# A change to a kernel

A Trainium2 kernel in Tile for eight cores. Each change is traced through the code before it is run; then its result is given, and at the end why.

## The inputs

From the reference program:

~~~python
D_MODEL = 2048
BATCH = 1
SEQ = 256
DEPTH = 2
N_META = 16
EPS = 1e-6
NEG = -1e30
ATT_BLOCK = 128
SWA_HEADS = 16
SWA_KV_HEADS = 4
SWA_HEAD_DIM = 64
SWA_WINDOW = 128
MLA_HEADS = 16
MLA_Q_RANK = 512
MLA_KV_RANK = 256
MLA_NOPE_DIM = 64
MLA_ROPE_DIM = 32
MLA_V_DIM = 64
ROPE_THETA = 10000.0
REC_EXPAND = 128
REC_HEADS = D_MODEL // REC_EXPAND
REC_VDIM = D_MODEL // REC_HEADS
REC_CHUNK = 64
D_FF = 5632
CONV_WIDTH = 3
N_ATT_LAYERS = (DEPTH + 1) // 2
N_REC_LAYERS = DEPTH // 2
SWA_Q = SWA_HEADS * SWA_HEAD_DIM
SWA_KV = SWA_KV_HEADS * SWA_HEAD_DIM
ATT_IN = SWA_Q + 2 * SWA_KV + MLA_Q_RANK + MLA_KV_RANK + MLA_ROPE_DIM
ATT_OUT = SWA_Q + MLA_HEADS * MLA_V_DIM
REC_K = REC_HEADS * REC_EXPAND
REC_V = REC_HEADS * REC_VDIM
REC_IN = 2 * REC_K + 2 * REC_V
kernel_name = 'hybrid_swa_mla_hgrn2_convffn_meta'
_drawn_inputs = setup_float32
def setup_float32(seed: int = 0) -> dict:
    key = jax.random.key(0)
    ks = jax.random.split(key, 24)
    f32 = jnp.float32
    def w(k, shape, fan_in):
        return jax.random.normal(k, shape, f32) * (fan_in ** -0.5)
    def gain(k, shape):
        return 1.0 + 0.02 * jax.random.normal(k, shape, f32)
    NA, NR = N_ATT_LAYERS, N_REC_LAYERS
    return {
        'x': jax.random.normal(ks[0], (BATCH, SEQ, D_MODEL), f32),
        'meta_tokens': jax.random.normal(ks[1], (N_META, D_MODEL), f32),
        'mix_norm': gain(ks[2], (DEPTH, D_MODEL)),
        'ffn_norm': gain(ks[3], (DEPTH, D_MODEL)),
        'final_norm': gain(ks[4], (D_MODEL,)),
        'att_w_in': w(ks[5], (NA, D_MODEL, ATT_IN), D_MODEL),
        'att_sinks': 0.5 * jax.random.normal(ks[6], (NA, SWA_HEADS), f32),
        'mla_q_norm': gain(ks[7], (NA, MLA_Q_RANK)),
        'mla_w_uq': w(ks[8], (NA, MLA_Q_RANK, MLA_HEADS * (MLA_NOPE_DIM + MLA_ROPE_DIM)), MLA_Q_RANK),
        'mla_kv_norm': gain(ks[9], (NA, MLA_KV_RANK)),
        'mla_w_ukv': w(ks[10], (NA, MLA_KV_RANK, MLA_HEADS * (MLA_NOPE_DIM + MLA_V_DIM)), MLA_KV_RANK),
        'att_w_out': w(ks[11], (NA, ATT_OUT, D_MODEL), ATT_OUT),
        'rec_w_in': w(ks[12], (NR, D_MODEL, REC_IN), D_MODEL),
        'rec_lower_bounds': jax.random.normal(ks[13], (NR, REC_K), f32),
        'rec_out_norm': gain(ks[14], (NR, REC_VDIM)),
        'rec_w_out': w(ks[15], (NR, REC_V, D_MODEL), REC_V),
        'ffn_w_up': w(ks[16], (DEPTH, D_MODEL, D_FF), D_MODEL),
        'ffn_w_gate': w(ks[17], (DEPTH, D_MODEL, D_FF), D_MODEL),
        'ffn_conv_w': w(ks[18], (DEPTH, CONV_WIDTH, D_FF), CONV_WIDTH),
        'ffn_conv_b': 0.01 * jax.random.normal(ks[19], (DEPTH, D_FF), f32),
        'ffn_w_down': w(ks[20], (DEPTH, D_FF, D_MODEL), D_FF),
    }
def setup_float32(seed=0):
    import zlib
    import numpy as np
    out = dict(_drawn_inputs(seed))
    spreads = {}
    factors = {'mix_norm': 3.524,
     'final_norm': 8.204,
     'att_sinks': 64.0,
     'mla_q_norm': 8.0,
     'mla_kv_norm': 8.0,
     'rec_out_norm': 18.172,
     'ffn_conv_b': 39.971,
     'ffn_norm': 8.0}
    for name, (base, spread) in spreads.items():
        noise = np.random.default_rng([zlib.crc32(name.encode()), seed]).standard_normal(out[name].shape)
        drawn = base * np.exp(spread * noise) if base else spread * noise
        out[name] = jnp.asarray(drawn.astype(out[name].dtype))
    for name, factor in factors.items():
        out[name] = (out[name] * factor).astype(out[name].dtype)
    return out
def setup_inputs():
    return {k: jnp.asarray(v).astype(jnp.bfloat16) for k, v in setup_float32(0).items()}
~~~

## The kernel

This version passes the check below. Parts that the changes do not touch are left out, as marked.

~~~python
import numpy as np
import ml_dtypes
import concourse.bass as bass
from concourse import mybir
A = mybir.AluOpType
F = mybir.ActivationFunctionType
X = mybir.AxisListType.X
BF, F16, F32, I32 = mybir.dt.bfloat16, mybir.dt.float16, mybir.dt.float32, mybir.dt.int32
CORES = ("core_a", "core_b", "hbm")
EPS = 1e-6
D = 2048
# ... lines 12 to 19 stand in the diff
        "x": (None, None, CORES),
        "meta_tokens": (None, CORES),
        "mix_norm": (None, CORES),
        "ffn_norm": (None, CORES),
        "final_norm": (CORES,),
        "att_w_in": (None, CORES, None),
# ... lines 26 to 38 left out
def _consts16():
# ... lines 40 to 49 left out
    swa = np.where((d >= 0) & (d < 128), 0.0, -60000.0)
    mla = np.where(d >= 0, 0.0, -60000.0)
    for nm, m in (("swa", swa), ("mla", mla)):
# ... lines 53 to 64 left out
def _consts32():
# ... lines 66 to 68 left out
    sn = np.concatenate([-sin, sin], 0)
# ... lines 70 to 77 left out
def _pack(parts, dt):
    off, cols, o = {}, [], 0
    for n, a in parts.items():
        off[n] = (o, a.shape[1])
        cols.append(a)
        o += a.shape[1]
    return np.ascontiguousarray(np.concatenate(cols, 1).astype(dt)), off
def kernel(tc, ins, outs):
    nc = tc.nc
    V, S, P, T = nc.vector, nc.scalar, nc.gpsimd, nc.tensor
    out = outs[0]
    G = [list(range(8))]
# ... lines 90 to 99 stand in the diff
    pe = early.__enter__()
    pz = tc.sbuf_pool(name="s1p", bufs=1)
    pz_ = pz
    pz = pz.__enter__()
    def mm():
        return pm.tile([128, 512], F32, name="mm", tag="mm")
# ... lines 106 to 121 stand in the diff
    b16, ob = _pack(pk16b, np.float16)
    rot, selm = _consts32()
    dA, dB = nc.inline_tensor(a16, name="c16a"), nc.inline_tensor(b16, name="c16b")
    dR, dS = nc.inline_tensor(rot, name="crot"), nc.inline_tensor(selm, name="csel")
    dbf = nc.inline_tensor(np.eye(128).astype(ml_dtypes.bfloat16), name="cbf")
    xA = pz.tile([72, 2, 256], BF, name="xA")
    xB = pz.tile([128, 256], BF, name="xB")
    identb = pp.tile([128, 128], BF, name="identb")
    graw = pz.tile([5, 256], BF, name="graw")
    w1 = [pz.tile([128, 2336], BF, name=f"w1{c}") for c in range(2)]
    t16a = pp.tile([128, a16.shape[1]], F16, name="t16a")
    t16b = pp.tile([128, b16.shape[1]], F16, name="t16b")
    rott = pe.tile([128, 544], F32, name="rott")
    sel = pe.tile([16, 256], F32, name="sel")
    lraw = pe.tile([128, 1], BF, name="lraw")
    sraw = pe.tile([128, 2], BF, name="sraw")
    wuq_raw = pe.tile([128, 4, 192], BF, name="wuq_raw")
# ... lines 139 to 145 stand in the diff
    nc.scalar.dma_start(out=identb[:], in_=dbf[:, :])
# ... lines 147 to 155 stand in the diff
        ld(out=lraw[16 * a:16 * a + 16, :], in_=ins[src][0].rearrange("(q a) -> a q", a=w)[a % 4].rearrange("(q o) -> q o", o=1))
    ld(out=rott[64:128, :], in_=dR[:, :])
    ld(out=sel[:], in_=dS[:, :])
    ld(out=sraw[:], in_=ins["att_sinks"][0:1, :].broadcast_to([128, 2]))
    ld(out=t16b[:], in_=dB[:, :])
    ld(out=wuq_raw[:], in_=ins["mla_w_uq"][0].rearrange("(p a) n -> p a n", a=4))
    ld(out=wukv[:], in_=ins["mla_w_ukv"][0].rearrange("(p a) n -> p a n", a=2))
    ld(out=cwraw[0:6, :], in_=ins["ffn_conv_w"].rearrange("l i p -> (l i) p"))
    ld(out=cwraw[6:8, :], in_=ins["ffn_conv_b"][:, :])
    ld(out=oraw[:], in_=ins["rec_out_norm"].rearrange("a p -> p a"))
# ... lines 166 to 171 stand in the diff
    P.memset(onesb[:], 1.0)
    P.memset(ones16[:], 1.0)
    P.memset(ones32[:], 1.0)
    for k, v in enumerate((EPS, EPS / (YS * YS), CLAMP)):
        P.memset(cst[:, k:k + 1], v)
    eps1, epsy, clamp = (cst[:, k:k + 1] for k in range(3))
    gains = pp.tile([128, 2, 5], F32, name="gains")
    gsc = pp.tile([128, 2, 5], F32, name="gsc")
# ... lines 180 to 190 left out
    wuq = pe.tile([128, 4, 2, 128], BF, name="wuq")
    wukk = pe.tile([128, 2, 128], BF, name="wukk")
# ... lines 193 to 204 left out
        ps = tp(BF)
# ... lines 206 to 210 left out
    N = [h[1] for h in HALVES]
# ... lines 212 to 218 left out
    og = [[sh(pp, [128, 8, N[i]], F16, f"og{i}_{k}") for k in range(2)] for i in range(2)]
    actg = [[sh(pp, [128, 8 if j < 5 else 4, N[i]], F16, f"act{i}_{j}") for j in range(6)] for i in range(2)]
    zd = [[sh(pe, [128, 8, N[i]], F16, f"zd{i}_{k}") for k in range(3)] for i in range(2)]
    latg = [sh(pe, [128, 6, N[i]], F16, f"latg{i}") for i in range(2)]
# ... lines 223 to 225 left out
    with tc.collective(replica_groups=G, shared_outs=[t[:] for t in shared], sems=NSEM) as cc:
        nsem = [0]
        def send(dst, src, acq, **how):
            sem = cc.sems[nsem[0]]
            nsem[0] += 1
            inc = cc.remote_dma_broadcast_einops(dst, src, remote_sem=sem, **how)
# ... lines 232 to 235 left out
        def rows_to_rstd(i, g8, scale, eps, name, lo=0):
# ... lines 237 to 242 left out
        def sigmoid(dst, x, t):
            S.activation(t, x, F.Relu, bias=clamp[0:dst.shape[0], :])
            S.activation(t, t, F.Exp, bias=clamp[0:dst.shape[0], :], scale=-1.0)
            S.activation(t, t, F.Ln, bias=1.0)
            S.activation(dst, t, F.Exp, scale=-1.0)
        def send_ss(pool, i, sq, k, lo=0):
            n = N[i] - lo
            ps = tp()
            for c in range(2):
                T.matmul(ps[0:1, 0:n], onesb[:, 0:1], sq[:, c, :], start=c == 0, stop=c == 1)
# ... lines 253 to 259 stand in the diff
            for c in range(2):
                for k, (q0, qn) in enumerate(tiles):
                    src = xA[:, k, 128 * c:128 * c + 128] if i == 0 else xB[:, 128 * c:128 * c + 128]
                    T.transpose(pv[:, c, q0 - t0:q0 - t0 + qn], src, identb[0:qn, 0:qn])
            h1 = pz.tile([128, 2, n], F16, name=f"h1{i}")
            for c in range(2):
                V.tensor_scalar(h1[:, c, :], pv[:, c, :], gains[:, c, 0:1], None, A.mult)
# ... lines 267 to 273 stand in the diff
            zr = pz.tile([128, n], F16, name=f"zr{i}")
            def group(lts, evict):
                ps = mm()
                for k, lt in enumerate(lts):
                    for c in range(2):
                        T.matmul(ps[:, k * n:k * n + n], lt(c), h1[:, c, :], start=c == 0, stop=c == 1)
                evict(ps[:, 0:len(lts) * n].rearrange("p (k t) -> p k t", t=n))
            def lat(a):
                o, w = (1536, 4) if a < 4 else (2048, 2)
                return lambda c: w1[c][:, o + a % 4:o + 128 * w:w]
            if i == 0:
                for c in range(2):
                    V.tensor_copy(wkv[c][:].rearrange("p (j s d) -> p j s d", j=4, s=2),
# ... lines 287 to 292 stand in the diff
            V.tensor_copy(zr[96:128, :], ps[96:128, 0:n])
            send(zd[i][2][0:96], zl[:], zd[i][2][:], rearrange="R (S q) a t -> S (a q) R t", sizes={"q": 16})
            for j0 in range(0, 4, 2):
                def ev(p, j0=j0):
                    for s2 in range(2):
                        dst = zkv[:].rearrange("p (j s) t -> p j s t", s=2)[:, j0:j0 + 2, s2, :]
# ... lines 299 to 309 stand in the diff
            for c in range(2):
                h = hs[i][:, c, lo:]
                if scale == 1.0:
# ... lines 313 to 316 left out
            sq = pp.tile([128, 2, n], BF, name="sq", tag=f"sq{i}")
            S.activation(sq[:], hs[i][:, :, lo:], F.Square)
            return y, sq
# ... lines 320 to 329 stand in the diff
            for c in range(2):
# ... lines 331 to 353 stand in the diff
        abuf = [pp.tile([128, 274], F16, name=f"abuf{j}") for j in range(6)]
        for j in range(6):
            P.memset(abuf[j][:, 0:2], 0.0)
        def ffn_up(l, i, ssk):
            lo = 14 if l == 1 and i == 0 else 0
            t0, nl = HALVES[i][0] + lo, N[i] - lo
            la = 2 if lo else 0
            n = nl - la
            r16 = rows_to_rstd(i, ssg[i][ssk], 1.0 / (D * YS * YS), epsy, f"r16_{l}{i}", lo)
            hv = hview(i, lo)
# ... lines 364 to 371 stand in the diff
                        T.matmul(dst, wf(k), hv[:, k // 2, k % 2, la:], start=k == 0, stop=k == 15)
                if j < 5:
                    def col(s_):
                        if j < 2:
                            return lambda k: wa[l][k // 8][:, k % 8, s_, 128 * j:128 * j + 128]
                        o = 512 * s_ + 128 * (j - 2)
                        return lambda k: wb[l][k // 4][:, k % 4, o:o + 128]
                    gate, up = ps[:, 0:nl], ps[:, 256:256 + n]
                    run(gate, col(1))
                    run(up, col(0), la)
                else:
                    run(ps[:, 0:nl], lambda k: wb[l][k // 4][:, k % 4, 384:512])
                    gate, up = ps[64:128, 0:nl], ps[0:64, la:nl]
                rg = r16[0:m, :] if j < 5 else r16[64:128, :]
                a = abuf[j]
# ... lines 387 to 393 stand in the diff
                V.scalar_tensor_tensor(c1[0:m, :], a[0:m, 1 + b0:1 + b0 + n], tap(1), c1[0:m, :], A.mult, A.add)
                V.scalar_tensor_tensor(c1[0:m, :], a[0:m, b0:b0 + n], tap(0), c1[0:m, :], A.mult, A.add)
                V.tensor_tensor(w[0:m, :], w[0:m, :], c1[0:m, :], A.mult)
                sg = pp.tile([128, n], F32, name="sg", tag="sg", bufs=3)
                sigmoid(sg[0:m, :], c1[0:m, :], c1[0:m, :])
                ac = pp.tile([128, n], F16, name="ac", tag="ac", bufs=6)
                V.tensor_tensor(ac[0:m, :], w[0:m, :], sg[0:m, :], A.mult)
                dst = actg[i][j][:, :, 0:n]
# ... lines 402 to 405 left out
        def ffn_down(l, i, gi, ssk):
            lo = 16 if l == 1 and i == 0 else 0
            n = N[i] - lo
            pss = [mm(), mm()]
            for c in range(2):
                for j in range(6):
                    nr = 8 if j < 5 else 4
                    for r in range(nr):
                        T.matmul(pss[c][:, 0:n], wdn[l][j][:, r, 128 * c:128 * c + 128], actg[i][j][:, r, 0:n],
# ... lines 415 to 444 stand in the diff
        vs = pt_.tile([128, 3, 64], F16, name="vs")
        vm = pt_.tile([128, 3, 128], F16, name="vm")
        qm = [[pt_.tile([128, N[i]], F16, name=f"qm{i}{h}") for h in range(2)] for i in range(2)]
        km = [pt_.tile([128, 272], F16, name=f"km{h}") for h in range(2)]
        def redsum(dst, src, rows, lhsT):
            for r in range(8):
                T.matmul(dst, lhsT, src[rows, r, :], start=r == 0, stop=r == 7)
# ... lines 452 to 457 stand in the diff
            c32t = pt_.tile([128, n], F32, name=f"c32{i}")
            V.tensor_tensor(c32t[0:96, :], psl[0:96, 0:n], rstd[0:96, :], A.mult)
            lsq = pt_.tile([128, n], F16, name=f"lsq{i}")
            cg = pt_.tile([128, n], F16, name=f"cg{i}")
# ... lines 462 to 480 stand in the diff
                    T.matmul(psr[64:96, s_ * n:s_ * n + n], C16[w][96:128, :], zd[i][2][96:128, r, :],
                             start=r == 0, stop=r == 7, tile_position=(96, 64))
            ra = pt_.tile([128, n], F32, name=f"ra{i}")
            rb = pt_.tile([128, n], F32, name=f"rb{i}")
            V.tensor_tensor(ra[64:96, :], psr[64:96, 0:n], rott[64:96, t0:t0 + n], A.mult)
            V.tensor_tensor(rb[64:96, :], psr[64:96, n:2 * n], rott[64:96, 272 + t0:272 + t0 + n], A.mult)
# ... lines 487 to 533 stand in the diff
                    S.activation(es[0:qn, h:c:2], nm_[0:qn, h:c:2], F.Exp, bias=sink[0:qn, h:h + 1])
# ... lines 535 to 549 stand in the diff
            ptv = pst[:, 0:nkt * 2 * n].rearrange("p (k h q) -> p k h q", k=nkt, h=2)
            for kt in range(nkt):
                k0, kn = KT[kt]
                for h in range(2):
                    for k in range(nq):
                        T.transpose(ptv[0:kn, kt, h, qn * k:qn * k + qn], pw[:, k, h, k0:k0 + kn], id16[0:qn, 0:qn])
# ... lines 556 to 561 stand in the diff
                    T.matmul(pob[64 * h:64 * h + 64, 0:n], vals(h, kt, kn), PT[0:kn, kt, h, :], start=kt == 0, stop=kt == nkt - 1)
# ... lines 563 to 573 stand in the diff
            c = len(tiles)
            ps = tp()
            for s_ in range(2):
                T.matmul(ps[:, s_ * n:s_ * n + n], sel[:, 128 * s_:128 * s_ + 128], lssg[i][:], start=True, stop=True)
            rq = pt_.tile([128, 2, n], F32, name=f"rqk{i}")
            rms(rq[:], ps[:, 0:2 * n].rearrange("p (s t) -> p s t", s=2), 1.0, eps1)
            ps = tp()
            for k, (q0, _) in enumerate(tiles):
# ... lines 582 to 636 stand in the diff
        ffn_load_up(1)
        ffn_down(0, 0, 1, 2)
        ffn_down(0, 1, 1, 2)
        ffn_load_down(1)
        RT = (((0, 16), (16, 128)), ((0, 128),))
        q16 = [pr.tile([128, 2, N[i]], F16, name=f"q16_{i}") for i in range(2)]
        k16 = [pr.tile([128, 2, N[i]], F16, name=f"k16_{i}") for i in range(2)]
        Fd = [pr.tile([128, 2, N[i]], F32, name=f"Fd{i}") for i in range(2)]
# ... lines 645 to 654 left out
        def rec_in(i, ssk):
            n = N[i]
            r16 = rows_to_rstd(i, ssg[i][ssk], 1.0 / (D * YS * YS), epsy, f"rr_{i}")
            rb = r16[:].rearrange("p (o t) -> p o t", o=1).broadcast_to([128, 2, n])
            for s_ in (1, 0, 2, 3):
# ... lines 660 to 664 left out
                pv = ps[:, 0:2 * n].rearrange("p (h t) -> p h t", h=2)
                if s_ == 2:
                    V.tensor_tensor(iT[i][:], pv, rb, A.mult)
                    for h in range(2):
                        pz = tp(F16)
# ... lines 670 to 682 left out
        def rec_core(i):
            n = N[i]
            b0 = 16 if i == 0 else 0
            lv = tp()[:, 0:384].rearrange("p (l h t) -> p l h t", l=6, h=2)
            l0 = tp()[0:16, 0:160].rearrange("p (l h t) -> p l h t", l=5, h=2) if i == 0 else None
            A_ = am[i]
# ... lines 689 to 696 left out
                return pr.tile([128, 2, n], F16, name="X", tag=f"X{i}", bufs=3)
            diag(0, q16[i], k16[i])
            Fi, Gi = Fd[i], Gd[i]
            for li, hh in enumerate((1, 2, 4, 8, 16, 32, 64)):
                lo = 0 if hh <= 8 else b0
# ... lines 702 to 704 left out
                Xt = xtile()
# ... lines 706 to 711 left out
                if hh <= 16:
                    diag(li + 1, Xt, Xt)
                    if i == 0 and hh == 8:
                        t0_ = pr.tile([16, 5, 2, 16], F16, name="t0_")
                        V.tensor_tensor(t0_[:], l0, lev[0:16, 0:5, :, 0:16].broadcast_to([16, 5, 2, 16]), A.mult)
                        a0 = pr.tile([16, 2, 16], F32, name="a0")
                        V.tensor_reduce(a0[:], t0_[:].rearrange("p l h t -> p h t l"), X, A.add)
# ... lines 719 to 731 stand in the diff
            V.tensor_reduce(al[:], tl[:].rearrange("p l h t -> p h t l"), X, A.add)
            for b in range(4):
                c = slice(32 * b, 32 * b + 32)
                (S.copy if b % 2 else V.tensor_copy)(A_[c, :, c], al[c, :, :])
            Xt = xtile()
            cross = []
            if i == 0:
                V.tensor_tensor(Xt[:, :, 16:144], q16[0][:, :, 16:144], Fi[:, :, 16:144], A.mult)
                V.tensor_tensor(Xt[:, :, 0:16], k16[0][:, :, 0:16], Gi[:, :, 0:16], A.mult)
                cross.append((Xt, 0, 16, 16, 0))
                V.tensor_tensor(kA[:, :, 0:16], Xt[:, :, 0:16], Fi[:, :, 143:144].broadcast_to([128, 2, 16]), A.mult)
                V.tensor_tensor(kA[:, :, 16:144], k16[0][:, :, 16:144], Gi[:, :, 16:144], A.mult)
# ... lines 744 to 756 stand in the diff
                if i == 0:
                    T.matmul(po[:, h * n:h * n + 16], vr[0:16, h, 0, :], am0[:, h, :], start=True, stop=True)
                dst = po[:, h * n + b0:h * n + b0 + 128]
                for z, (vi, sn, a) in enumerate(cm):
                    T.matmul(dst, vr[0:sn, h, vi, :], a[0:sn, h, :], start=z == 0, stop=False)
                T.matmul(dst, vr[:, h, 2 * i + (1 if i == 0 else 0), :], A_[:, h, :], start=False, stop=True)
            lo = 14 if i == 0 else 0
            w = n - lo
            pov = po[:, 0:2 * n].rearrange("p (h t) -> p h t", h=2)[:, :, lo:]
            sq = pr.tile([128, 2, w], BF, name="osq", tag=f"osq{i}")
            S.activation(sq[:], pov, F.Square)
            ps = tp()
            T.matmul(ps[:, 0:2 * w], onesb[:], sq[:].rearrange("p h t -> p (h t)"), start=True, stop=True)
            gr = pr.tile([128, 2, w], F32, name="gr", tag=f"gr{i}")
            rms(gr[:], ps[:, 0:2 * w].rearrange("p (h t) -> p h t", h=2), 1.0 / 128, eps1)
            V.scalar_tensor_tensor(gr[:], gr[:], ogain[:], sgg[i][:, :, lo:], A.mult, A.mult)
            oo = pr.tile([128, 2, w], F16, name="oo", tag=f"oo{i}")
            for h in range(2):
                V.tensor_tensor(oo[:, h, :], pov[:, h, :], gr[:, h, :], A.mult)
# ... lines 776 to 785 stand in the diff
        rec_proj(1)
        ffn_up(1, 1, 3)
        def final(i, y):
            lo = N[i] - 128
            ps = tp(F16)
            for c in range(2):
                T.transpose(ps[:, 128 * c:128 * c + 128], y[:, c, :], id16)
# ... lines 793 to 801 left out
            for k in range(2):
                r_ = slice(4 * k, 4 * k + 4)
                if k:
                    S.mul(ob_[:, r_, :], gv[:, r_, :], rc[:])
                else:
                    V.tensor_scalar(ob_[:, r_, :], gv[:, r_, :], rc[:], None, A.mult)
                nc.sync.dma_start(out=out[0, 128 * i:128 * i + 128, 1024 * k:1024 * k + 1024].rearrange("t (r f) -> t r f", r=4),
# ... lines 809 to 815 stand in the diff
~~~

## The check

Each version is built for the chip and then run in the instruction-level simulator with its race detector on. The run must end, and the outputs must be finite and agree with the reference within bounds. A version can fail by a data race, a semaphore race, a deadlock, NaN or inf, wrong values, a read of memory that it has not written, or a refusal by the build. The simulator fills memory that was never written with NaN and refuses most reads of bytes that still belong to an earlier tile. Tile gives a tile its slot at its first write; tiles of one tag take their slots in the order in which the code first writes them, while other ready work may be reordered; a deadlock over slots is found when the kernel is built.

## Change 1, to the kernel above

~~~diff
--- before.py
+++ after.py
@@ -12,8 +12,8 @@
 HALVES = ((0, 144, ((0, 72), (72, 72))), (144, 128, ((144, 128),)))
 KT = ((0, 72), (72, 72), (144, 128))
 YS = 16.0
-DEPTH = 3
 AS = 64.0
+WARM = 44
 CLAMP = 40.0
 def input_shard_spec():
     return {
@@ -90,10 +90,8 @@
     pid = nc.sync.partition_id()
     persist = tc.sbuf_pool(name="persist", bufs=1)
     pp = persist.__enter__()
-    psmm = tc.psum_pool(name="psmm", bufs=4)
+    psmm = tc.psum_pool(name="psmm", bufs=6)
     pm = psmm.__enter__()
-    psatt = tc.psum_pool(name="psatt", bufs=1)
-    pa = psatt.__enter__()
     pstp = tc.psum_pool(name="pstp", bufs=2)
     pt = pstp.__enter__()
     early = tc.sbuf_pool(name="early", bufs=1)
@@ -106,16 +104,24 @@
     def tp(dt=F32):
         return pt.tile([128, 512 if dt == F32 else 1024], dt, name="tp", tag="tp")
     wdmas = []
-    def wload(dst, src):
-        d = nc.sync.dma_start(out=dst, in_=src)
-        if len(wdmas) >= DEPTH:
+    ld = nc.sync.dma_start
+    def wload(dst, src, depth=3, after=None):
+        d = ld(out=dst, in_=src)
+        dep = after if after is not None else wdmas[-depth].ins if len(wdmas) >= depth else None
+        if dep is not None:
             tc.add_manual_dep(
-                d.ins, wdmas[-DEPTH].ins.name,
+                d.ins, dep.name,
                 mybir.DependencyInfo(mybir.DependencyClass.Sync, mybir.DependencyReason.DATA),
                 reason="keep the DMA queues shallow for the exchanges",
             )
         wdmas.append(d)
         return d
+    def queue_after(ins, other):
+        tc.add_manual_dep(
+            ins.ins, other.ins.name,
+            mybir.DependencyInfo(mybir.DependencyClass.NoSync, mybir.DependencyReason.DATA),
+            reason="its data comes late",
+        )
     S.preload_act_table_set("natural_log_exp_and_others")
     pk16a, pk16b = _consts16()
     a16, oa = _pack(pk16a, np.float16)
@@ -139,7 +145,6 @@
     wukv = pe.tile([128, 2, 256], BF, name="wukv")
     cwraw = pe.tile([8, 704], BF, name="cwraw")
     oraw = pp.tile([128, 1], BF, name="oraw")
-    ld = nc.sync.dma_start
     ld(out=xA[0:16, 0, :], in_=ins["meta_tokens"][:, :])
     ld(out=xA[16:72, 0, :], in_=ins["x"][0, 0:56, :])
     ld(out=xA[:, 1, :], in_=ins["x"][0, 56:128, :])
@@ -147,9 +152,9 @@
     nc.scalar.dma_start(out=graw[0:2, :], in_=ins["mix_norm"][:, :])
     nc.scalar.dma_start(out=graw[2:4, :], in_=ins["ffn_norm"][:, :])
     nc.scalar.dma_start(out=graw[4:5, :], in_=ins["final_norm"].rearrange("(o p) -> o p", o=1))
+    ld(out=xB[:], in_=ins["x"][0, 128:256, :])
     for c in range(2):
-        wload(w1[c][:], ins["att_w_in"][0, 128 * c:128 * c + 128, :])
-    ld(out=xB[:], in_=ins["x"][0, 128:256, :])
+        ld(out=w1[c][:], in_=ins["att_w_in"][0, 128 * c:128 * c + 128, :])
     ld(out=t16a[:], in_=dA[:, :])
     for a in range(6):
         src, w = ("mla_q_norm", 4) if a < 4 else ("mla_kv_norm", 2)
@@ -166,6 +171,11 @@
     C16 = {n: t16a[:, o:o + w] for n, (o, w) in oa.items()} | {n: t16b[:, o:o + w] for n, (o, w) in ob.items()}
     id16 = C16["ident"]
     onesb = pp.tile([128, 128], BF, name="onesb")
+    warm = pz.tile([128, 128], BF, name="warm")
+    P.memset(warm[:], 0.0)
+    wps = mm()
+    for _ in range(WARM):
+        T.matmul(wps[:, 0:128], warm[:], warm[:], start=True, stop=True)
     ones16 = pp.tile([128, 64], F16, name="ones16")
     ones32 = pp.tile([8, 128], F32, name="ones32")
     cst = pp.tile([128, 3], F32, name="cst")
@@ -253,7 +263,8 @@
             row = pool.tile([1, n], F32, name="ssrow", tag=f"ssrow{i}", bufs=2)
             V.tensor_copy(row[:], ps[0:1, 0:n])
             send(ssg[i][k][:, lo:], row[:], ssg[i][k][:], repeat="R p t -> S (R p) t")
-        def s1(i):
+        s1st = {}
+        def s1a(i):
             t0, n, tiles = HALVES[i]
             ps = tp(BF)
             pv = ps[:, 0:2 * n].rearrange("p (c t) -> p c t", c=2)
@@ -267,7 +278,10 @@
             S.copy(hs[i][:], pv)
             sq = pz.tile([128, 2, n], BF, name=f"sq1{i}")
             S.activation(sq[:], pv, F.Square)
-            send_ss(pz, i, sq, 0)
+            s1st[i] = h1, sq
+        def s1b(i):
+            t0, n, tiles = HALVES[i]
+            h1, sq = s1st[i]
             zq = pz.tile([128, 8, n], F16, name=f"zq{i}")
             zkv = pz.tile([128, 8, n], F16, name=f"zkv{i}")
             zl = pz.tile([128, 6, n], F16, name=f"zl{i}")
@@ -287,6 +301,7 @@
                                   w1[c][:, 1024:1536].rearrange("p (s j d) -> p j s d", s=2, j=4))
             group([lat(a) for a in range(0, 3)], lambda p: V.tensor_copy(zl[:, 0:3, :], p))
             group([lat(a) for a in range(3, 6)], lambda p: S.copy(zl[:, 3:6, :], p))
+            send_ss(pz, i, sq, 0)
             ps = mm()
             for c in range(2):
                 T.matmul(ps[96:128, 0:n], w1[c][:, 2304:2336], h1[:, c, :], start=c == 0, stop=c == 1)
@@ -299,11 +314,13 @@
                         (S.copy if s2 else V.tensor_copy)(dst, p)
                 group([lambda c, j=j: wkv[c][:, 128 * j:128 * j + 128] for j in range(j0, j0 + 2)], ev)
             send(zd[i][1][:], zkv[:], zd[i][1][:], rearrange="R p S t -> S p R t")
+            lastev = []
             for g, (a, b) in enumerate(((0, 3), (3, 6), (6, 8))):
                 group([lambda c, k=k: w1[c][:, 128 * k:128 * k + 128] for k in range(a, b)],
-                      lambda p, a=a, b=b, g=g: (S.copy if g % 2 else V.tensor_copy)(zq[:, a:b, :], p))
+                      lambda p, a=a, b=b, g=g: lastev.append((S.copy if g % 2 else V.tensor_copy)(zq[:, a:b, :], p)))
             send(zd[i][0][:], zq[:], zd[i][0][:], rearrange="R p S t -> S p R t")
             send(zd[i][2][96:128], zr[96:128, :], zd[i][2][:], repeat="R p t -> S p R t")
+            return lastev[-1]
         def residual(i, pss, scale, gi, ssk, lo=0):
             n = N[i] - lo
             y = pp.tile([128, 2, n], F16, name="y", tag=f"y{i}")
@@ -320,10 +337,9 @@
         def hview(i, lo):
             n = N[i] - lo
             return hg[i][:].rearrange("p r c t -> p (r c t)")[:, 0:16 * n].rearrange("p (r c t) -> p r c t", r=8, c=2)
-        def ship(i, y, sq, ssk, lo=0):
+        def ship(i, y, lo=0):
             send(hview(i, lo).rearrange("p r c t -> p r (c t)"), y[:].rearrange("p c t -> p (c t)"), hg[i][:],
                  repeat="R p f -> S p R f")
-            send_ss(pp, i, sq, ssk, lo)
         def proj(i, w, srcs, gi, ssk, lo=0):
             n = N[i] - lo
             pss = [mm(), mm()]
@@ -331,23 +347,30 @@
                 for z, (k, s_) in enumerate(srcs):
                     T.matmul(pss[c][:, 0:n], w[k // 8][:, k % 8, 128 * c:128 * c + 128], s_, start=z == 0, stop=z == 15)
             y, sq = residual(i, pss, 1.0, gi, ssk, lo)
-            ship(i, y, sq, ssk, lo)
+            ship(i, y, lo)
+            return lambda: send_ss(pp, i, sq, ssk, lo)
         wa, wb, wdn = {}, {}, {}
-        def ffn_load_up(l):
+        def ffn_load_up(l, depth=3):
             wa[l] = [pp.tile([128, 8, 2, 256], BF, name=f"wa{l}{k}", tag=f"wa{k}") for k in range(2)]
             wb[l] = [pp.tile([128, 4, 960], BF, name=f"wb{l}{k}", tag=f"wb{k}") for k in range(4)]
             w = [ins[nm][l].rearrange("(c p) n -> p c n", p=128) for nm in ("ffn_w_up", "ffn_w_gate")]
             for s_ in (1, 0):
-                for k in range(2):
-                    wload(wa[l][k][:, :, s_, :], w[s_][:, 8 * k:8 * k + 8, 0:256])
-            for s_ in (1, 0):
                 for k in range(4):
-                    wload(wb[l][k][:, :, 512 * s_:512 * s_ + 448], w[s_][:, 4 * k:4 * k + 4, 256:704])
+                    wload(wa[l][k // 2][:, 4 * (k % 2):4 * (k % 2) + 4, s_, :], w[s_][:, 4 * k:4 * k + 4, 0:256], depth)
+            for k in range(4):
+                for s_ in (1, 0):
+                    wload(wb[l][k][:, :, 512 * s_:512 * s_ + 448], w[s_][:, 4 * k:4 * k + 4, 256:704], depth)
+        def ffn_copy(l, after=None):
+            for k in range(4):
+                c = V.tensor_copy(wb[l][k][:, :, 448:512], wb[l][k][:, :, 896:960])
+                if after is not None:
+                    queue_after(c, after)
         def ffn_load_down(l):
             wdn[l] = [pp.tile([128, 8 if j < 5 else 4, 256], BF, name=f"wd{l}{j}", tag=f"wd{j}") for j in range(6)]
             dv = ins["ffn_w_down"][l].rearrange("(r i) n -> r i n", r=8)
             for j in range(5):
-                wload(wdn[l][j][:], dv[:, 128 * j:128 * j + 128, :].rearrange("r p n -> p r n"))
+                for k in range(2):
+                    wload(wdn[l][j][:, 4 * k:4 * k + 4, :], dv[4 * k:4 * k + 4, 128 * j:128 * j + 128, :].rearrange("r p n -> p r n"))
             dl = dv[:, 640:704, :].rearrange("r (a p) n -> a r p n", a=4)
             for a in range(4):
                 ld(out=wdn[l][5][:, a, :], in_=dl[a])
@@ -364,8 +387,7 @@
             for j in range(6):
                 m = 128 if j < 5 else 64
                 if j == 4 and i == 0:
-                    for k in range(4):
-                        V.tensor_copy(wb[l][k][:, :, 448:512], wb[l][k][:, :, 896:960])
+                    ffn_copy(l, last_w)
                 ps = mm()
                 def run(dst, wf, la=0):
                     for k in range(16):
@@ -387,7 +409,7 @@
                 tap = lambda k: cw[0:m, j, 3 * l + k:3 * l + k + 1]
                 V.tensor_tensor(a[0:m, 2 + t0:2 + t0 + nl], gate, rg, A.mult)
                 w = pp.tile([128, n], F32, name="w", tag="w", bufs=3)
-                V.scalar_tensor_tensor(w[0:m, :], up, 1.0 / AS, r16[0:m, la:], A.mult, A.mult)
+                last_w = V.scalar_tensor_tensor(w[0:m, :], up, 1.0 / AS, r16[0:m, la:], A.mult, A.mult)
                 c1 = pp.tile([128, n], F32, name="c1", tag="c1", bufs=3)
                 b0 = t0 + la
                 S.activation(c1[0:m, :], a[0:m, 2 + b0:2 + b0 + n], F.Identity, bias=cw[0:m, j, 6 + l:7 + l], scale=tap(2))
@@ -415,30 +437,37 @@
                                  start=j == 0 and r == 0, stop=j == 5 and r == nr - 1)
             y, sq = residual(i, pss, AS, gi, ssk, lo)
             if l == 0:
-                ship(i, y, sq, ssk)
-            else:
-                send_ss(pp, i, sq, ssk, lo)
+                ship(i, y)
+            send_ss(pp, i, sq, ssk, lo)
             return y
         lsel = pe.tile([128, 2], F16, name="lsel")
         V.memset(lsel[0:96, :], 0.0)
         V.memset(lsel[0:64, 0:1], 1.0)
         V.memset(lsel[64:96, 1:2], 1.0)
-        s1(0)
-        s1(1)
+        everything = {mybir.EngineType.PE, mybir.EngineType.Activation, mybir.EngineType.DVE, mybir.EngineType.Pool}
+        order = tc.manual_schedule(engines=everything)
+        order.__enter__()
+        s1a(0)
+        s1a(1)
+        s1b(0)
+        first_load = s1b(1)
         small_consts()
         mla_weights()
         late_consts()
         pz_.__exit__(None, None, None)
         attp = tc.sbuf_pool(name="attp", bufs=1)
         pt_ = attp.__enter__()
-        def split_load(pool, nm, src):
+        def split_load(pool, nm, src, depth=3):
             w = [pool.tile([128, 8, 256], BF, name=f"{nm}{k}") for k in range(2)]
-            for k in range(2):
-                wload(w[k][:], src[1024 * k:1024 * k + 1024, :].rearrange("(c p) n -> p c n", p=128))
+            for k in range(4):
+                wload(w[k // 2][:, 4 * (k % 2):4 * (k % 2) + 4, :], src[512 * k:512 * k + 512, :].rearrange("(c p) n -> p c n", p=128), depth)
             return w
-        ffn_load_up(0)
-        wout = split_load(pt_, "wout", ins["att_w_out"][0])
-        ffn_load_down(0)
+        wout = split_load(pt_, "wout", ins["att_w_out"][0], 2)
+        tc.add_manual_dep(
+            wdmas[0].ins, first_load.ins.name,
+            mybir.DependencyInfo(mybir.DependencyClass.Sync, mybir.DependencyReason.DATA), reason="the first exchange goes ahead",
+        )
+        ffn_load_up(0, 2)
         qs = [[pt_.tile([64, N[i]], F16, name=f"qs{i}{h}") for h in range(2)] for i in range(2)]
         ks = pt_.tile([64, 272], F16, name="ks")
         vT = [pt_.tile([128, N[i]], F16, name=f"vT{i}") for i in range(2)]
@@ -452,6 +481,7 @@
         def s2(i):
             t0, n, tiles = HALVES[i]
             rstd = rows_to_rstd(i, ssg[i][0], 1.0 / D, eps1, f"r1_{i}")
+            yield
             full = slice(0, 128)
             psl = mm()
             redsum(psl[0:96, 0:n], zd[i][2], slice(0, 96), id16[0:96, 0:96])
@@ -462,19 +492,30 @@
             V.tensor_scalar(cg[0:96, :], c32t[0:96, :], lgain[0:96, :], None, A.mult)
             send(latg[i][:], cg[0:96, :], latg[i][:], repeat="R (a q) t -> S (R q) a t", sizes={"q": 16})
             S.activation(lsq[0:96, :], c32t[0:96, :], F.Square)
+            yield
+            pskv = mm()
+            redsum(pskv[:, 0:n], zd[i][1], full, id16)
+            V.tensor_tensor(ks[0:64, t0:t0 + n], pskv[0:64, 0:n], rstd[0:64, :], A.mult)
+            V.tensor_tensor(vT[i][64:128, :], pskv[64:128, 0:n], rstd[64:128, :], A.mult)
+            yield
             ps = tp()
             T.matmul(ps[0:2, 0:n], lsel[0:96, :], lsq[0:96, :], start=True, stop=True)
             row = pt_.tile([2, n], F32, name=f"lrow{i}")
             V.tensor_copy(row[:], ps[0:2, 0:n])
             send(lssg[i][:], row[:], lssg[i][:], repeat="R p t -> S (R p) t")
-            pskv = mm()
-            redsum(pskv[:, 0:n], zd[i][1], full, id16)
-            V.tensor_tensor(ks[0:64, t0:t0 + n], pskv[0:64, 0:n], rstd[0:64, :], A.mult)
-            V.tensor_tensor(vT[i][64:128, :], pskv[64:128, 0:n], rstd[64:128, :], A.mult)
+            yield
             psq = mm()
             redsum(psq[:, 0:n], zd[i][0], full, id16)
             for h in range(2):
                 V.scalar_tensor_tensor(qs[i][h][:], psq[64 * h:64 * h + 64, 0:n], 0.125, rstd[64 * h:64 * h + 64, :], A.mult, A.mult)
+            yield
+            for k, (q0, qn) in enumerate(KT):
+                if not (t0 <= q0 < t0 + n):
+                    continue
+                pv = tp(F16)
+                T.transpose(pv[0:qn, 0:64], vT[i][64:128, q0 - t0:q0 - t0 + qn], id16[64:128, 64:128])
+                S.copy(vs[0:qn, k, :], pv[0:qn, 0:64])
+            yield
             psr = mm()
             for s_, w in ((0, "idk"), (1, "perm")):
                 for r in range(8):
@@ -487,47 +528,42 @@
             V.tensor_tensor(ra[64:96, :], ra[64:96, :], rb[64:96, :], A.add)
             for h in range(2):
                 V.tensor_tensor(km[h][64:96, t0:t0 + n], ra[64:96, :], rstd[64:96, :], A.mult)
-            for k, (q0, qn) in enumerate(KT):
-                if not (t0 <= q0 < t0 + n):
-                    continue
-                pv = tp(F16)
-                T.transpose(pv[0:qn, 0:64], vT[i][64:128, q0 - t0:q0 - t0 + qn], id16[64:128, 64:128])
-                S.copy(vs[0:qn, k, :], pv[0:qn, 0:64])
+            yield
         def attend(i, nm, lhs, rhs, vals, sinks, o):
             t0, n, tiles = HALVES[i]
             nk = t0 + n
             qn = tiles[0][1]
             nq = len(tiles)
-            ps = pa.tile([128, 2, 512], F32, name="att", tag="att")
             mask = C16[nm + "AB"[i]]
-            if i == 0:
-                sv = ps[0:72, :, 0:288].rearrange("p a (h k) -> p a h k", h=2)
-                for k in range(2):
-                    for h in range(2):
-                        T.matmul(sv[:, k, h, :], C16["big"][0:72, 0:72], mask[0:72, 144 * k:144 * k + 144], start=True, stop=False)
-                        T.matmul(sv[:, k, h, :], lhs(h, 72 * k, 72), rhs(h, nk), start=False, stop=True)
-            else:
-                sv = ps[:, :, 0:272].rearrange("p (a h) k -> p a h k", a=1)
-                for h in range(2):
-                    T.matmul(sv[:, 0, h, :], C16["big"], mask, start=True, stop=False)
-                    T.matmul(sv[:, 0, h, :], lhs(h, 0, 128), rhs(h, nk), start=False, stop=True)
-            sv3 = ps[0:72, :, 0:288].rearrange("p a (h k) -> p a h k", h=2) if i == 0 else ps[:, :, 0:272]
+            nz = 2 * nq
+            sv = []
             u = nm + str(i)
             nm_ = pt_.tile([128, 4], F32, name="nm" + u)
+            for a in range(2):
+                ps = mm()
+                if i == 0:
+                    pv = ps[0:72, 0:288].rearrange("p (h k) -> p h k", h=2)
+                    ent = [(a, h, pv[:, h, :], C16["big"][0:72, 0:72], mask[0:72, 144 * a:144 * a + 144]) for h in range(2)]
+                    red, dst = pv, nm_[0:72, 2 * a:2 * a + 2]
+                else:
+                    ent = [(0, a, ps[:, 0:272], C16["big"], mask)]
+                    red, dst = ps[:, 0:272], nm_[:, a:a + 1]
+                for k, h, d_, bg, mk in ent:
+                    T.matmul(d_, bg, mk, start=True, stop=False)
+                    T.matmul(d_, lhs(h, qn * k, qn), rhs(h, nk), start=False, stop=True)
+                    sv.append((k, h, d_))
+                V.tensor_reduce(dst, red, X, A.max, negate=True)
             sm = pt_.tile([128, 4], F32, name="sm" + u)
             c = 2 * nq
-            nmv = nm_[0:qn, 0:c]
-            nmx = nmv.rearrange("p (a h) -> p a h", h=2) if i == 0 else nmv
-            V.tensor_reduce(nmx, sv3, X, A.max, negate=True)
             if sinks:
                 for k in range(nq):
                     V.tensor_tensor(nm_[0:qn, 2 * k:2 * k + 2], nm_[0:qn, 2 * k:2 * k + 2], nsink[0:qn, :], A.min)
+            yield
             Pt = pt_.tile([128, 2 * 2 * 144], F16, name="P" + u)
             pw = Pt[0:qn, 0:c * nk].rearrange("p (a h k) -> p a h k", a=nq, h=2)
-            for k in range(nq):
-                for h in range(2):
-                    z = 2 * k + h
-                    S.activation(pw[:, k, h, :], sv[:, k, h, :], F.Exp, bias=nm_[0:qn, z:z + 1], accum_out=sm[0:qn, z:z + 1])
+            for k, h, d_ in sv:
+                z = 2 * k + h
+                S.activation(pw[:, k, h, :], d_, F.Exp, bias=nm_[0:qn, z:z + 1], accum_out=sm[0:qn, z:z + 1])
             if sinks:
                 es = pt_.tile([128, 4], F32, name="es" + u)
                 for h in range(2):
@@ -535,15 +571,9 @@
                 V.tensor_tensor(sm[0:qn, 0:c], sm[0:qn, 0:c], es[0:qn, 0:c], A.add)
             V.reciprocal(sm[0:qn, 0:c], sm[0:qn, 0:c])
             dg = pt_.tile([128, 4, 128], F16, name="dg" + u)
-            pob = mm()
-            for k in range(nq):
-                for h in range(2):
-                    z = 2 * k + h
-                    V.tensor_scalar(dg[0:qn, z, 0:qn], id16[0:qn, 0:qn], sm[0:qn, z:z + 1], None, A.mult)
-                    T.matmul(pob[64 * h:64 * h + 64, 256 + qn * k:256 + qn * k + qn], ones16[0:qn, :], dg[0:qn, z, 0:qn],
-                             start=True, stop=True)
-            rs = pt_.tile([128, n], F32, name="rs" + u)
-            S.copy(rs[:], pob[:, 256:256 + n])
+            for z in range(c):
+                V.tensor_scalar(dg[0:qn, z, 0:qn], id16[0:qn, 0:qn], sm[0:qn, z:z + 1], None, A.mult)
+            yield
             nkt = 2 if i == 0 else 3
             PT = pt_.tile([128, nkt, 2, n], F16, name="PT" + u)
             pst = tp(F16)
@@ -556,6 +586,14 @@
             V.tensor_copy(PT[0:72, 0:2], ptv[0:72, 0:2])
             if i == 1:
                 S.copy(PT[:, 2], ptv[:, 2])
+            pob = mm()
+            for k in range(nq):
+                for h in range(2):
+                    T.matmul(pob[64 * h:64 * h + 64, 256 + qn * k:256 + qn * k + qn], ones16[0:qn, :], dg[0:qn, 2 * k + h, 0:qn],
+                             start=True, stop=True)
+            rs = pt_.tile([128, n], F32, name="rs" + u)
+            S.copy(rs[:], pob[:, 256:256 + n])
+            yield
             for h in range(2):
                 for kt in range(nkt):
                     kn = KT[kt][1]
@@ -563,11 +601,12 @@
             V.tensor_tensor(o[:], pob[:, 0:n], rs[:], A.mult)
         osb = [[pt_.tile([128, N[i]], F16, name=f"o{i}{k}") for k in range(2)] for i in range(2)]
         def s3_swa(i):
-            attend(i, "swa",
+            yield from attend(i, "swa",
                    lambda h, q0, qn: qs[i][h][:, q0:q0 + qn],
                    lambda h, nk: ks[:, 0:nk],
                    lambda h, kt, kn: vs[0:kn, kt, :], True, osb[i][0])
             send(og[i][0][:], osb[i][0][:], og[i][0][:], repeat="R p t -> S p R t")
+            yield
         def s3_lat(i):
             t0, n, tiles = HALVES[i]
             qn = tiles[0][1]
@@ -582,55 +621,69 @@
                 T.matmul(ps[0:qn, k:k + 1], lssg[i][:, q0 - t0:q0 - t0 + qn], sel[:, 128:129], start=True, stop=True)
             y = pt_.tile([128, 2], F32, name=f"rkc{i}")
             rms(y[0:qn, 0:c], ps[0:qn, 0:c], 1.0, eps1[0:qn, :])
+            pqs = []
+            for h in range(2):
+                pq = mm()
+                for a in range(4):
+                    T.matmul(pq[:, 0:n], wuq[:, a, h, :], latg[i][:, a, :], start=a == 0, stop=a == 3)
+                pqs.append(pq)
+            pk = mm()
+            for a in range(2):
+                T.matmul(pk[:, 0:n], wukk[:, a, :], latg[i][:, 4 + a, :], start=a == 0, stop=a == 1)
+            wk = wukv[:].rearrange("p a (h s d) -> p a s h d", h=2, s=2)
+            for k, (q0, _) in enumerate(tiles):
+                for a in range(2):
+                    T.matmul(pk[0:qn, 256 + 128 * k:384 + 128 * k], latg[i][:, 4 + a, q0 - t0:q0 - t0 + qn], wk[:, a, 1],
+                             start=a == 0, stop=a == 1)
+            yield
             sc = 96.0 ** -0.5
             csq = pt_.tile([128, n], F32, name=f"csq{i}")
             V.scalar_tensor_tensor(csq[64:128, :], rq[64:128, 0, :], sc, rott[64:128, t0:t0 + n], A.mult, A.mult)
             for h in range(2):
-                pq = mm()
-                for a in range(4):
-                    T.matmul(pq[:, 0:n], wuq[:, a, h, :], latg[i][:, a, :], start=a == 0, stop=a == 3)
-                V.scalar_tensor_tensor(qm[i][h][0:64, :], pq[0:64, 0:n], sc, rq[0:64, 0, :], A.mult, A.mult)
+                V.tensor_tensor(km[h][0:64, t0:t0 + n], pk[64 * h:64 * h + 64, 0:n], rq[64 * h:64 * h + 64, 1, :], A.mult)
+            for h, pq in enumerate(pqs):
                 ta = pt_.tile([128, n], F32, name=f"ta{i}{h}")
                 tb = pt_.tile([128, n], F32, name=f"tb{i}{h}")
                 V.tensor_tensor(ta[64:96, :], pq[64:96, 0:n], csq[64:96, :], A.mult)
                 V.tensor_tensor(tb[64:96, :], pq[96:128, 0:n], csq[96:128, :], A.mult)
+                V.scalar_tensor_tensor(qm[i][h][0:64, :], pq[0:64, 0:n], sc, rq[0:64, 0, :], A.mult, A.mult)
                 V.tensor_tensor(qm[i][h][64:96, :], ta[64:96, :], tb[64:96, :], A.add)
-            wk = wukv[:].rearrange("p a (h s d) -> p a s h d", h=2, s=2)
-            pk = mm()
-            for a in range(2):
-                T.matmul(pk[:, 0:n], wukk[:, a, :], latg[i][:, 4 + a, :], start=a == 0, stop=a == 1)
-            for h in range(2):
-                V.tensor_tensor(km[h][0:64, t0:t0 + n], pk[64 * h:64 * h + 64, 0:n], rq[64 * h:64 * h + 64, 1, :], A.mult)
-            for k, (q0, _) in enumerate(tiles):
-                pv = mm()
-                for a in range(2):
-                    T.matmul(pv[0:qn, 0:128], latg[i][:, 4 + a, q0 - t0:q0 - t0 + qn], wk[:, a, 1], start=a == 0, stop=a == 1)
-                S.mul(vm[0:qn, 2 * i + k, :], pv[0:qn, 0:128], y[0:qn, k:k + 1])
+            for k in range(c):
+                S.mul(vm[0:qn, 2 * i + k, :], pk[0:qn, 256 + 128 * k:384 + 128 * k], y[0:qn, k:k + 1])
+            yield
         def s3_mla(i):
-            attend(i, "mla",
+            yield from attend(i, "mla",
                    lambda h, q0, qn: qm[i][h][0:96, q0:q0 + qn],
                    lambda h, nk: km[h][0:96, 0:nk],
                    lambda h, kt, kn: vm[0:kn, kt, 64 * h:64 * h + 64], False, osb[i][1])
             send(og[i][1][:], osb[i][1][:], og[i][1][:], repeat="R p t -> S p R t")
-        s2(0)
-        s3_swa(0)
-        s2(1)
-        s3_lat(0)
-        s3_mla(0)
-        s3_swa(1)
-        s3_lat(1)
-        s3_mla(1)
-        for i in range(2):
-            proj(i, wout, [(k, og[i][k // 8][:, k % 8, :]) for k in range(16)], 2, 1)
+            yield
+        gens = {f"{nm}{i}": f(i) for nm, f in (("S", s2), ("W", s3_swa), ("L", s3_lat), ("M", s3_mla)) for i in range(2)}
+        def att_proj(i):
+            return proj(i, wout, [(k, og[i][k // 8][:, k % 8, :]) for k in range(16)], 2, 1)
+        def go(steps):
+            for g in steps.split():
+                next(gens[g])
+        go("S0 S0 S0 S0 S0 S0 W0 S1 S1 L0 S1 S1 S0 L0 W0 M0 W0 S1 M0 W0 S1 W1 M0 L1 S1 M0 L1 W1 M1 W1 M1 W1")
+        p0 = att_proj(0)
+        go("M1")
+        p0()
+        go("M1")
+        p1 = att_proj(1)
+        p1()
+        order.__exit__(None, None, None)
+        order = tc.manual_schedule(engines={mybir.EngineType.Pool})
+        order.__enter__()
         attp.__exit__(None, None, None)
         early.__exit__(None, None, None)
         recp = tc.sbuf_pool(name="recp", bufs=1)
         pr = recp.__enter__()
+        ffn_load_down(0)
         wri = [pr.tile([128, 16, 256], BF, name=f"wri{s_}") for s_ in range(4)]
         rw = ins["rec_w_in"][0].rearrange("(c p) (s n) -> s p c n", p=128, s=4)
         for s_ in (1, 0, 2, 3):
-            for k in range(2):
-                wload(wri[s_][:, 8 * k:8 * k + 8, :], rw[s_][:, 8 * k:8 * k + 8, bass.ds(pid * 256, 256)])
+            for k in range(4):
+                wload(wri[s_][:, 4 * k:4 * k + 4, :], rw[s_][:, 4 * k:4 * k + 4, bass.ds(pid * 256, 256)])
         ffn_up(0, 0, 1)
         ffn_up(0, 1, 1)
         wro = split_load(pr, "wro", ins["rec_w_out"][0])
@@ -719,13 +772,13 @@
                         am0 = pr.tile([16, 2, 16], F16, name="headatt")
                         V.tensor_copy(am0[:], a0[:])
                     continue
-                ps = pa.tile([128, 2, 512], F32, name="att", tag="att")
+                ps = mm()
                 for h in range(2):
                     for s0 in range(0, 128, 2 * hh):
-                        T.matmul(ps[s0:s0 + hh, 0, hh * h:hh * h + hh], Xt[:, h, b0 + s0:b0 + s0 + hh],
+                        T.matmul(ps[s0:s0 + hh, hh * h:hh * h + hh], Xt[:, h, b0 + s0:b0 + s0 + hh],
                                  Xt[:, h, b0 + s0 + hh:b0 + s0 + 2 * hh], start=True, stop=True)
                 for s0 in range(0, 128, 2 * hh):
-                    S.copy(A_[s0:s0 + hh, :, s0 + hh:s0 + 2 * hh], ps[s0:s0 + hh, 0, 0:2 * hh].rearrange("p (h t) -> p h t", h=2))
+                    S.copy(A_[s0:s0 + hh, :, s0 + hh:s0 + 2 * hh], ps[s0:s0 + hh, 0:2 * hh].rearrange("p (h t) -> p h t", h=2))
             tl = pr.tile([128, 6, 2, 32], F16, name="tl", tag=f"tl{i}")
             V.tensor_tensor(tl[:], lv, lev.broadcast_to([128, 6, 2, 32]), A.mult)
             al = pr.tile([128, 2, 32], F32, name="al", tag=f"al{i}")
@@ -744,13 +797,13 @@
             else:
                 V.tensor_tensor(Xt[:], q16[1][:], Fi[:], A.mult)
                 cross += [(kA, 0, 16, 0, 0), (kA, 16, 128, 0, 1)]
-            ps = pa.tile([128, 2, 512], F32, name="att", tag="att")
+            ps = mm()
             cm = []
             for z, (kx, s0, sn, q0, vi) in enumerate(cross):
                 for h in range(2):
-                    T.matmul(ps[0:sn, z, 128 * h:128 * h + 128], kx[:, h, s0:s0 + sn], Xt[:, h, q0:q0 + 128], start=True, stop=True)
+                    T.matmul(ps[0:sn, 256 * z + 128 * h:256 * z + 128 * h + 128], kx[:, h, s0:s0 + sn], Xt[:, h, q0:q0 + 128], start=True, stop=True)
                 a = pr.tile([128, 2, 128], F16, name="ac_", tag=f"ac_{i}{z}")
-                S.copy(a[0:sn], ps[0:sn, z, 0:256].rearrange("p (h t) -> p h t", h=2))
+                S.copy(a[0:sn], ps[0:sn, 256 * z:256 * z + 256].rearrange("p (h t) -> p h t", h=2))
                 cm.append((vi, sn, a))
             po = mm()
             for h in range(2):
@@ -776,10 +829,10 @@
                 send(og[i][h][:, :, 0:w], oo[:, h, :], og[i][h][:], repeat="R p t -> S p R t")
         def rec_proj(i):
             lo = 14 if i == 0 else 0
-            proj(i, wro, [(k, og[i][k % 2][:, k // 2, 0:N[i] - lo]) for k in (*range(0, 16, 2), *range(1, 16, 2))], 3, 3, lo)
+            proj(i, wro, [(k, og[i][k % 2][:, k // 2, 0:N[i] - lo]) for k in (*range(0, 16, 2), *range(1, 16, 2))], 3, 3, lo)()
         rec_in(0, 2)
+        rec_core(0)
         rec_in(1, 2)
-        rec_core(0)
         rec_proj(0)
         rec_core(1)
         ffn_up(1, 0, 3)
@@ -809,7 +862,8 @@
                                   in_=ob_[:, r_, :])
         final(0, ffn_down(1, 0, 4, 4))
         final(1, ffn_down(1, 1, 4, 4))
+        order.__exit__(None, None, None)
         assert nsem[0] <= NSEM, nsem[0]
     recp.__exit__(None, None, None)
-    for p in (pstp, psatt, psmm, persist):
+    for p in (pstp, psmm, persist):
         p.__exit__(None, None, None)
~~~

### Trace

1. Hunks in order.
   - `DEPTH` goes and `WARM = 44` comes.
   - PSUM pools become psmm 6 + pstp 2; psatt (two banks) goes.
   - `wload` takes `depth` and `after`; `queue_after` is new.
   - xB loads before w1, and w1 uses plain `ld`.
   - `warm` tile plus 44 matmuls into an `mm` tile.
   - `s1` splits into `s1a`/`s1b`; `send_ss` moves behind the latent groups; `s1b` returns its last eviction.
   - `ship` loses `send_ss`; `proj` returns it as a closure.
   - FFN loads are cut finer; `ffn_copy` waits behind `last_w`.
   - `manual_schedule` covers PE, ACT, DVE and Pool until after attention, then Pool only.
   - `s2`, `attend`, `s3_*` become generators stepped by `go`; scores move from `att` to two `mm` tiles; `pk` carries both k and v.
   - `ffn_load_down(0)` moves later; rec uses `mm` for `att`; `rec_core(0)` precedes `rec_in(1)`.

2. Banks: 6 + 2 = 8 of 2 KiB each, and each `mm` tile is [128, 512] F32, one bank. The old sum was 4 + 2 + 2 = 8. It fits.

3. Warm-up: `P.memset(warm[:], 0.0)` writes all 128 columns before the matmuls read them. `wps` has only PE accesses, each `start=True`, and is never read, so its slot goes free after matmul 44. Closed.

4. `wload`: the first wout load has an empty `wdmas` and no dep. The third takes `wdmas[-2]`, the first. `wdmas[0]` waits for `first_load`, which is `lastev[-1]`, the `V.tensor_copy` of g = 2 in `s1b(1)`. That copy needs x, w1 and gains, all plain loads. No cycle.

5. FFN tiles: `wa[l][k // 2][:, 4 * (k % 2):...]` covers 8 chunks in each of 2 tiles for k = 0..3. `wb` loads columns 0:448 and 512:960; `ffn_copy` fills 448:512 from 896:960 before j = 5 reads 384:512. `last_w` is set at j = 0..3 before its use at j = 4, and both are on DVE. Closed.

6. Scores in `attend`: for i = 0, trip a fills `ps[0:72, 0:288]`, two groups of 144 columns closed one after the other, and reduces to `nm_[0:72, 2a:2a+2]`. For i = 1, trip a fills 272 columns and reduces to `nm_[:, a:a+1]`. The exps use z = 2k + h, the same columns. `pk` uses 0:144, 256:384 and 384:512; each later `start` comes after the previous group in that bank has closed. Values hold.

7. Step counts: S yields 7 times, W 4, L 2, M 4. The string gives S0 7, S1 7, W0 4, W1 4, L0 2, L1 2, M0 4, M1 2, and M1 is stepped twice more later. No `next` overruns.

8. Exchanges: L0(1) needs latg and lssg, sent in S0(2) and S0(4). `att_proj(0)` needs og[0], sent by W0(4) and M0(4). `att_proj(1)` follows W1(4) and M1(4). Every waited-for send comes earlier in the common order. No cycle between cores from these.

9. Do six `mm` slots suffice when PE, ACT and DVE each hold code order? Slots live across yields: W(1) and M(1) leave 2 score tiles until their second step; W(3) and M(3) leave `pob` until the fourth; L(1) leaves `pq`, `pq`, `pk` until L(2).
   - First stretch: W0(1) 2 live; S1(2) `psl` transient; L0(1) 5 live; S1(3) `pskv` is a sixth, freed by its DVE reads; S0(7) `psr` is again a sixth; L0(2) leaves 2; W0(2) leaves 0. Fits.
   - Middle: M0(1) 2; W0(3) 3; S1(5) `psq` transient fourth; M0(2) 1; W0(4) 0.
   - Next: S1(6) only tp; W1(1) 2; M0(3) 3; L1(1) 6; then S1(7) does `psr = mm()`, a seventh tile.

10. Which holder can free a slot while PE stands at that `psr`?
   - M0's `pob`: its next accesses, `T.matmul(pob[64 * h...` in M0(4), come after `psr` in PE order. Blocked.
   - The two `pq`: read by DVE in L1(2). Before them in DVE order stand S1(7)'s `V.tensor_tensor(ra[64:96, :], psr[...` and its companions, which need `psr`. Blocked.
   - `pk`: the DVE read into `km` in L1(2) is blocked the same way.
   - W1's two score tiles: DVE has already reduced them; the remaining accesses are the ACT exps of W1(2).

11. Can ACT reach those exps? In ACT's code order the instructions between are `S.mul(vm[0:qn, 2 * i + k, :], pk[0:qn, 256 + 128 * k:...], y...)` of L1(2). Their data, `pk`'s matmuls and `y`, came in L1(1), so by data alone ACT could pass and free W1's slots, and no cycle would exist.

12. That closure neglects the bank. In L1(2), `V.tensor_tensor(km[h][0:64, ...], pk[64 * h:64 * h + 64, 0:n], ...)` is traced before `S.mul(vm..., pk[...])`. Both read the one bank of `pk`, on overlapping quadrants (qn = 128 for i = 1). The Trainium skill's PSUM page says two engines must not touch one bank and quadrant at once, reads against reads included. Tile serializes any same-bank pair of two engines within a tile, so the ACT `S.mul` waits for the DVE `km` reads. Before this change k and v had separate `mm` tiles, `pk` and `pv`, so this edge is new.

13. The resulting chain: PE `psr` matmul waits for an `mm` slot; the only reachable releases are W1's scores, after the ACT exps; the exps stand behind `S.mul(vm)` in ACT's held order; `S.mul` waits for DVE `km`; `km` stands behind `ra`/`rb` in DVE's held order; `ra` needs the `psr` matmul. The chain closes. A rotating choice of slot does not help: counting six tiles back from `psr` gives W1's first score tile, held by the same exps.

14. Was the first L0 stretch the same? S0(7)'s `psr` was only the sixth tile there, so it got a slot without any L0(2) release. The fault is specific to M0's `pob` being live under W1(1) and L1(1).

15. Remaining places. After L1(2): W1(2), M1(1), W1(3) hold at most 3; `att_proj(0)` takes 2, then M1(3) one more. In rec, cross tiles use columns 0:256 and 256:512 of one bank, each matmul a closed group. Their ACT copy and the next PE write to that bank are serialized by Tile. `rec_core(0)` before `rec_in(1)` uses only index 0 data. The body of `send` is left out, so its acquire waits cannot be followed.

16. Ranking: the only fault found is the slot cycle at S1(7). It rests on code order per engine, not on timing, so it would be met on every schedule while building. It depends on two-engine reads of `pk`'s bank being ordered in trace order; without that edge ACT would free the slots. The forecast is a deadlock over `mm` slots.

Verdict before the run: it deadlocks (chance of passing: 21 in 100).

### Result

The version deadlocked.

~~~text
concourse.bass_interp.DeadlockException: Deadlock detected!
Tile wd15_1948 (needed by I-1959, InstDMACopy from kernel.py::376) is waiting for a slot of tag 'wd5' of pool 'persist' (bufs=1); all of that tag's slots are held by wd05_1086.
Tile mm_849 (needed by I-850, InstMatmult from kernel.py::522) is waiting for a slot of tag 'mm' (without tag= or offset=, a tile's tag is its name) of pool 'psmm' (bufs=6); all of that tag's slots are held by mm_795, mm_799, mm_816, mm_834, mm_839, mm_844.
If the tiles on a line above must be live at the same time, raise bufs= for their tag or give some of them another tag.
Core 0, ins I-851, InstMatmult from kernel.py::522 deadlocked waiting for instruction I-850, InstMatmult from kernel.py::522 to start in instruction I-851
Core 0, ins I-852, InstMatmult from kernel.py::522 deadlocked waiting for instruction I-851, InstMatmult from kernel.py::522 to start in instruction I-852
Core 0, ins I-859, InstMatmult from kernel.py::522 deadlocked waiting for instruction I-858, InstMatmult from kernels/tile_own_0
~~~

## Trying a fix

Steps 9 to 13 hold. `mm_849` is `psr` of S1's seventh step; `mm_795` and `mm_799` are W1's scores, `mm_816` M0's `pob`, `mm_834`, `mm_839` and `mm_844` L1's `pq`, `pq`, `pk`. The `wd5` line only follows. `psr` must precede L1 in the `go` string.

~~~diff
--- before.py
+++ after.py
@@ -665,5 +665,5 @@
             for g in steps.split():
                 next(gens[g])
-        go("S0 S0 S0 S0 S0 S0 W0 S1 S1 L0 S1 S1 S0 L0 W0 M0 W0 S1 M0 W0 S1 W1 M0 L1 S1 M0 L1 W1 M1 W1 M1 W1")
+        go("S0 S0 S0 S0 S0 S0 W0 S1 S1 L0 S1 S1 S0 L0 W0 M0 W0 S1 M0 W0 S1 W1 M0 S1 L1 M0 L1 W1 M1 W1 M1 W1")
         p0 = att_proj(0)
         go("M1")
~~~

`psr` becomes the fourth live `mm` tile, and DVE's `ra` and `rb` reads free it without any L1 work. L1 then brings the count to exactly six, and M0's last step needs no new tile. Every generator keeps its number of steps, and no send changes its place. The remaining risk is a second fault behind the deadlock, in the exchanges whose wait lines are left out. A pass is more likely than not. Chance of passing: 77 in 100.

The patched version passed the check.

The run confirms that moving `S1` ahead of `L1` removes the deadlock, so the patch cures the fault; the `wd5` wait went with it. It was not run on a chip. It gives up having L1's first matmuls ahead of `psr` in PE's order. "`psr` must precede L1" is too strong: by the count, `S1` could also follow the second `L1`, once M0's `pob` and L1's three tiles are read. No run tested that.

## Why change 1 failed

The deciding rule is that a tile takes a slot at its first write and keeps it through its accesses. The first half comes from the check's text; the second is borne out by the message's list of holders. What keeps W1's scores from ACT is likely the order between DVE and ACT on the bank of `pk`; the message does not name that link, and no run tested it alone. Before the change the scores had their own pool, psatt, `s2(1)` ran whole before `s3_lat(0)`, k and v had separate tiles, and no `manual_schedule` held the engines to code order.

On a chip. The build stops while the instructions are being ordered, so no program exists and nothing reaches a chip.

The trace in hindsight. Steps 9 and 10 decided it: the message's six holders are the ones that they count. Step 12's link, that ACT's `S.mul(vm...)` waits for the DVE `km` reads, rested on a Tile serialization rule; the message shows the scores still held but not why, so that link is likely only. Step 15 left the body of `send` open, as it is left out. The trace named no second fault, and the run of the patched version showed none. The patched version still has the L0 stretch that steps 9 and 14 cleared.

To carry over. When steps of several generators are interleaved by hand under a held engine order, count the live tiles of each tag at every `next`, and for a step that needs one more than `bufs`, look for one holder whose remaining accesses can all finish without that step. Follow what stands before those accesses on their own engines, and what that in turn waits for; two engines reading one PSUM tile can add a link.
